# A change to a kernel

A Trainium2 kernel in raw Bass. Each change is traced through the code before it is run; then its result is given, and at the end why.

## The inputs

From the reference program:

~~~python
D_MODEL = 1024
BATCH = 1
SEQ = 256
DEPTH = 2
GRID_W = 64
CTX_LEN = 256
N_MIXERS = 3
NORM_EPS = 1e-6
CHUNK = 64
GLA_HEADS = 4
GLA_KEY = D_MODEL // 2
GLA_VAL = D_MODEL
GLA_DK = GLA_KEY // GLA_HEADS
GLA_DV = GLA_VAL // GLA_HEADS
GLA_RANK = 16
GLA_GATE_NORM = 16.0
GLA_IN = 2 * GLA_KEY + 2 * GLA_VAL + 2 * GLA_RANK
RW_HEAD = 64
RW_HEADS = D_MODEL // RW_HEAD
RW_DECAY_LORA = 64
RW_A_LORA = 64
RW_G_LORA = 160
RW_GN_EPS = 64e-5
MB_INNER = 2 * D_MODEL
MB_HEADDIM = 64
MB_HEADS = MB_INNER // MB_HEADDIM
MB_GROUPS = 4
MB_HPG = MB_HEADS // MB_GROUPS
MB_STATE = 128
MB_BC = MB_GROUPS * MB_STATE
MB_CONV_W = 5
MB_CONV_CH = MB_INNER + 2 * MB_BC
MB_IN = 2 * MB_INNER + 2 * MB_BC + 2 * MB_HEADS
D_FF = 2816
N_EXPERTS = 8
TOP_K = 2
D_FF_EXPERT = 3584
N_GLA = len(range(0, DEPTH, N_MIXERS))
N_RWKV = len(range(1, DEPTH, N_MIXERS))
N_MAMBA = len(range(2, DEPTH, N_MIXERS))
N_DENSE = len(range(0, DEPTH, 2))
N_MOE = len(range(1, DEPTH, 2))
~~~

The reference program's inputs, by name, type and shape:

~~~text
x: float32 [1, 256, 1024]
c: float32 [1, 1024]
ctx: float32 [1, 256, 1024]
c_ctx: float32 [1024]
mod_w: float32 [2, 1024, 6144]
mod_b: float32 [2, 6144]
norm_g: float32 [2, 4, 1024]
gla_w_in: float32 [1, 1024, 3104]
gla_w_g2: float32 [1, 2, 16, 512]
gla_b_g: float32 [1, 2, 512]
gla_norm_g: float32 [1, 256]
gla_w_out: float32 [1, 1024, 1024]
rw_mu: float32 [1, 6, 1024]
rw_w_rkv: float32 [1, 3, 1024, 1024]
rw_w_o: float32 [1, 1024, 1024]
rw_w0: float32 [1, 2, 1024]
rw_w1: float32 [1, 2, 1024, 64]
rw_w2: float32 [1, 2, 64, 1024]
rw_a0: float32 [1, 2, 1024]
rw_a1: float32 [1, 2, 1024, 64]
rw_a2: float32 [1, 2, 64, 1024]
rw_g1: float32 [1, 1024, 160]
rw_g2: float32 [1, 160, 1024]
rw_k_k: float32 [1, 1024]
rw_k_a: float32 [1, 1024]
rw_r_k: float32 [1, 16, 64]
rw_ln_g: float32 [1, 1024]
rw_ln_b: float32 [1, 1024]
mb_w_in: float32 [0, 1024, 5184]
mb_conv_w: float32 [0, 5, 3072]
mb_conv_b: float32 [0, 3072]
mb_dt_bias: float32 [0, 2, 32]
mb_a_log: float32 [0, 2, 32]
mb_d: float32 [0, 32]
mb_norm_g: float32 [0, 2048]
mb_w_out: float32 [0, 2048, 1024]
ff_w_gu: float32 [1, 1024, 5632]
ff_w_d: float32 [1, 2816, 1024]
moe_router: float32 [1, 1024, 8]
moe_w_gu: float32 [1, 8, 1024, 7168]
moe_w_d: float32 [1, 8, 3584, 1024]
~~~

## The kernel

This version passes the check below. Parts that the changes do not touch are left out, as marked.

~~~python
import concourse.bass as bass
from concourse import mybir
from contextlib import ExitStack
import itertools
import numpy as np
F32 = mybir.dt.float32
ALU = mybir.AluOpType
ACT = mybir.ActivationFunctionType
AX = mybir.AxisListType
P = 128
D = 1024
KT = D // P
SEG = 256
# ... lines 14 to 68 left out
NE, FE = 8, 3584
# ... lines 70 to 102 left out
def hybrid_backbone(nc, A, out):
    ctx = ExitStack()
    with ctx:
# ... lines 106 to 117 left out
        ident = sb("ident", P)
        ones = sb("ones", P)
# ... lines 120 to 126 left out
        banks = ctx.enter_context(nc.psum_tensor("banks", [P, 8 * 512], F32))
        ps = [banks[:, 512 * i:512 * i + 512] for i in range(8)]
        def at(off, *dims):
            n = 1
            for d in dims:
                n *= d
            assert off + n <= ARENA, (off, n)
            v = arena[:, off:off + n]
            if len(dims) == 2:
                return v.rearrange("p (a b) -> p a b", a=dims[0])
            if len(dims) == 3:
                return v.rearrange("p (a b c) -> p a b c", a=dims[0], b=dims[1])
            return v
# ... lines 140 to 183 left out
        WL, AL = at(24576, SEG), at(24832, SEG)
        LW1, LA1, LG1 = at(25088, KT, P), at(26112, KT, P), at(27136, KT, GRK)
        LW2, LA2 = at(28416, D), at(29440, D)
        G1 = at(30464, SEG)
        G2 = masks2[0:GRK - P, 0:SEG]
        LW1_LAT, LA1_LAT = (v.rearrange("p (k n) -> p k n", k=KT) for v in (sq, ntmp))
        LW2_LAT, LA2_LAT = at(22528, D), at(23552, D)
        LM = [[at(30720 + 64 * (2 * m + q), CH) for q in range(2)] for m in range(6)]
        STRICT = [at(30720 + 64 * (12 + q), CH) for q in range(2)]
        INCL = [at(30720 + 64 * (14 + q), CH) for q in range(2)]
        EYE2 = at(30720 + 64 * 16, CH)
        EYES = EYE2.unsqueeze(1).to_broadcast([P, HP, CH])
        HEAD_ONES = at(31808, P)
        KAM = at(31968, HP)
        def by_pair(v):
            return v.rearrange("p (a b) -> p a b", a=HP)
        scan_tiles = [by_pair(arena[:, 18432 + 512 * n:18432 + 512 * n + 512]) for n in range(22) if not 8 <= n < 12]
        scan_tiles += [by_pair(ring[:, 512 * n:512 * n + 512]) for n in range(RING * SLOT // 512)]
        def double(n):
            return ring[:, 512 * n:512 * n + 1024].rearrange("p (a b) -> p a b", a=HP)
        WORK = []
        ring_tiles, arena_tiles = scan_tiles[18:], scan_tiles[:18]
        RING_NAMES = ("S", "SL", "TT6", "S5")
        ARENA_NAMES = ("Bt0", "Bt1", "Kt", "Lak", "Mrb", "Mrk", "W", "SA", "R")
        for d in range(2):
            WORK.append({name: double(8 * d + 2 * n) for n, name in enumerate(("AI0", "AI1", "Z0", "ZT"))})
            WORK[d].update(zip(RING_NAMES, ring_tiles[16 + d::2]))
            WORK[d].update(zip(ARENA_NAMES, arena_tiles[d::2]))
            WORK[d]["ST"] = X[:, :, CH * d:CH * d + CH]
        V_TOK = [by_pair(std[:, :]), by_pair(rstd[:, :])] + [X[:, :, CH * (2 + n):CH * (2 + n) + CH] for n in range(2)]
        U1 = sqn[:, :].rearrange("p (c a b) -> p c a b", c=SC, a=HP)
        E3 = [at(25088, SC, HP, CH), at(28416, SC, HP, CH)]
        GW2A, GW2B = at(4096, D), at(5120, D)
        HEAD_SUM = chunk_reset[:, 0:HP * 2 * HP].rearrange("p (a b) -> p a b", a=HP)
        HEAD_SPREAD = at(6144, HP, P)
        HEAD_STD, HEAD_RSTD = at(7168, SEG), at(7424, SEG)
        O3 = at(8192, KT, SEG)
        H3 = at(2048, KT, SEG)
        HTM = at(4096, 2, D)
        XG = at(6144, KT, CAP)
        HX = at(7040, FE // P, CAP)
        SX = at(10176, GT_N, CAP)
        YS = at(10960, D)
        HID_TM = at(10176, BLOCK)
        PG = at(11984, 2, CAP)
        PW = at(12208, 2, CAP)
        PWT = at(12432, SEG)
        YA = at(12688, 2, D)
        GAIN_ROW, GAIN_DIAG = [std[:, :], rstd[:, :]], at(15600, KT, P)
# ... lines 233 to 238 stand in the diff
        TRI = at(15216, NE, NE)
        SLOTS = at(15280, P)
        BEFORE = at(15408, P)
        MX = at(15536, 2)
        OT = at(15600, 2, D)
        OVER, BELOW, COUNT = (masks2[:, 16 * n:16 * n + MORE_PARTS] for n in range(3))
        EXPERT = masks2[:, 48:48 + MORE_PARTS].bitcast(mybir.dt.int32)
        COUNTS, SORT_KEY, RANK, ORDER, CAP_ROW, EXCESS, PLACE_ROW = (at(16640 + NE * n, NE) for n in range(7))
        SORT_GT, SORT_EQ, HOT, HOT_TMP = (at(16704 + NE * NE * n, NE, NE) for n in range(4))
        RK_SORTED, CMB_EXPERT = at(16960, 2, NE), at(16976, 2, NE)
        more_i = masks2[:, 64:64 + 2 * MORE_ITEMS + 1].bitcast(mybir.dt.int32)
        MORE_ON, MORE_PART = masks2[:, 96:96 + MORE_ITEMS], masks2[:, 112:112 + MORE_ITEMS]
        PICK = masks2[:, 128:128 + MORE_ITEMS * MORE_PARTS].rearrange("p (a b) -> p a b", a=MORE_ITEMS)
        def unit_places(w_o):
            places = [at(off, UNIT_SLOT) for off in (0, 17664, 19712, 25856, 27904)]
            places += [ring[:, SLOT * (c % RING):SLOT * (c % RING) + SLOT] for c in (w_o + 4, w_o + 5)]
            places += [at(29952, UNIT_SLOT)]
            places += [ring[:, SLOT * (c % RING):SLOT * (c % RING) + SLOT] for c in range(w_o, w_o + 4)]
            return places + [at(off, UNIT_SLOT) for off in (21760, 23808, 2048)] + [sqn[:, :]]
        AFTER_GATE, AFTER_W_O, AFTER_TURN = 7, 8, 14
        def unit_number(n, kind, u):
            return UNITS * n + PLACE_IN_NEED[kind, u]
        def unit_view(kind, u, i):
            cols = 2 * GCOLS if kind == "gu" else 2 * D
            return unit_slots[i][:, 0:cols].rearrange("p (k n) -> p k n", k=2)
        def unit_slot(n, kind, u, first):
            return (unit_number(n, kind, u) if first else PLACE_IN_NEED[kind, u]) % UNIT_RING
        def unit_landed(n, kind, u, first):
            place = PLACE_IN_NEED[kind, u]
            if first:
                return 16 * (unit_number(n, kind, u) // UNIT_RING + 1)
            per_item = len(range(place % UNIT_RING, UNITS, UNIT_RING))
            before = UNITS * NE // UNIT_RING - per_item * NE
            return 16 * (before + place // UNIT_RING + 1) + 16 * per_item * n
        def unit_done(n, kind, u):
            return unit_number(n, kind, u) + 1
        S = {n: sem(n) for n in (
            "x_in vec_in small_in consts zeroed "
            "ff_mm x_t x_t_out vec_t vec_out csil csil_zero mod_mm mod_copy mod_sel mod_add mod_out "
            "sq_ready sq_used std_ready nt_ready h_ready post_done "
            "pj pj_out gla_prep_v gla_prep_s kd_t kd_t_out "
            "att att_out att_m sup snew sinter y_out fn_sq fn_ss fn_std fn_done "
            "ff_sil ff_hid ffd ffo ffd_out "
            "rw_small lora_in mix_ready k_sq kn_mm kn_max kn_sqrt kn_rcp kn_done masks1 "
            "sums kam rates e3 e2 keys_b ident_a ident_z vt vt_out st_zero u_ready head_sets b_mm b_out ln_b mean_mm mean_sub var_sq var_mm var_std var_rcp spread gate_mm o_in "
            "h_tm h_tm_out rt_in logits ex_out sel pos route pg xg xg_out sil hid_tm hid_t hh pwt pwt_out yd_out sc sc_out res_t res_out gain_diag gain_mm gain_out fin_ss fin_ms fin_std unit_used "
            "v_chain s_chain p_chain out_c stored").split()}
        def mod(layer, j, k, sg):
            c = 96 * layer + 2 * (8 * j + k) + (1 - sg)
# ... lines 288 to 367 left out
        chunks, frees, first = [], [], {}
# ... lines 369 to 392 left out
        for half in range(2):
# ... lines 394 to 439 left out
        def _(sp):
# ... lines 441 to 481 left out
            def slot_given_up(i):
# ... lines 483 to 486 left out
                elif i == AFTER_TURN:
                    sp.wait_ge(S["h_tm"], 4)
# ... lines 489 to 513 left out
        def _(pool):
            g = nc.gpsimd
            n = [0]
            def link(ins):
                n[0] += 1
                ins.then_inc(S["p_chain"], 1)
                pool.wait_ge(S["p_chain"], n[0])
            g.memset(csil[0][:, :, :], 0.0).then_inc(S["csil_zero"], 1)
            link(g.memset(ident[:, :], 0.0))
            g.affine_select(out=ident[:, :], in_=ident[:, :], compare_op=ALU.not_equal, fill=1.0, base=0,
                            pattern=[[-1, P]], channel_multiplier=1).then_inc(S["consts"], 1)
            g.memset(ones[:, :], 1.0).then_inc(S["consts"], 1)
            link(g.memset(chunk_reset[:, :], 1.0))
            g.memset(chunk_reset[:, ::CH], 0.0).then_inc(S["consts"], 1)
# ... lines 528 to 531 left out
            g.affine_select(out=mask_fwd[:, :], in_=mask_fwd[:, :], compare_op=ALU.is_ge, fill=0.0, base=0,
                            pattern=[[1, P]], channel_multiplier=-1).then_inc(S["consts"], 1)
            g.affine_select(out=mask_bwd[:, :], in_=mask_bwd[:, :], compare_op=ALU.is_ge, fill=0.0, base=0,
                            pattern=[[-1, P]], channel_multiplier=1).then_inc(S["consts"], 1)
            pool.wait_ge(S["consts"], 5)
            link(g.memset(mask_fwd[0:CH, CH:P], 0.0))
            g.memset(mask_bwd[CH:P, 0:CH], 0.0).then_inc(S["consts"], 1)
# ... lines 539 to 597 left out
            pool.dma_start(RT[:, :, :], A["moe_router"][0].rearrange("(k p) n -> p k n", p=P)).then_inc(S["rt_in"], 16)
# ... lines 599 to 607 left out
            g.affine_select(out=TRI[:, :, :], in_=TRI[:, :, :], compare_op=ALU.is_gt, fill=0.0, base=0,
                            pattern=[[1, NE], [-1, NE]], channel_multiplier=0).then_inc(S["consts"], 1)
            g.affine_select(out=BEFORE[:, :], in_=BEFORE[:, :], compare_op=ALU.is_gt, fill=0.0, base=0,
                            pattern=[[1, P]], channel_multiplier=-1).then_inc(S["consts"], 1)
            g.iota(SLOTS[:, :], pattern=[[1, P]], base=0, channel_multiplier=0, allow_small_or_imprecise_dtypes=True).then_inc(S["consts"], 1)
# ... lines 613 to 615 left out
            ins.then_inc(S["consts"], 1)
        @block.tensor
        def _(pe):
            T = nc.tensor
            def stat(n, k, width, bank=7):
                pe.wait_ge(S["sq_ready"], KT * n + k + 1)
                T.matmul(ps[bank][:, 0:width], ones[:, :], sq[:, (k % 2) * TOK:(k % 2) * TOK + width],
# ... lines 623 to 626 left out
            pe.wait_ge(S["consts"], 6)
            pe.wait_ge(S["vec_in"], 16 * sum(len(p) for p in PACKS))
            for n, pack in enumerate(PACKS):
                rows = sum(r for _, r in pack)
                T.transpose(ps[6][:, n * P:n * P + rows], packs[0:rows, n, :], ident[0:rows, 0:rows]).then_inc(S["vec_t"], 1)
            pe.wait_ge(S["x_in"], 32)
            for k in range(KT):
                if k >= 6:
                    pe.wait_ge(S["x_t_out"], k - 5)
                for t in range(4):
                    ins = T.transpose(ps[k % 6][:, t * P:t * P + P], x_tm[:, t, k * P:k * P + P], ident[:, :])
# ... lines 638 to 649 left out
            def mod_select(r, bank):
                pe.wait_ge(S["mod_copy"], r + 1)
                pick = ident[:, :].rearrange("p (j b) -> p j b", b=32)[:, :, 0:2]
# ... lines 653 to 658 left out
            for r in range(KT):
                mod_step(0, r, ps[6])
                for k in (2 * r, 2 * r + 1) if r < KT // 2 else ():
                    pe.wait_ge(S["sq_ready"], k + 1)
                    T.matmul(ps[7][:, 0:TOK], ones[:, :], sq[:, (k % 2) * TOK:(k % 2) * TOK + TOK],
# ... lines 664 to 686 left out
            project(first["gla_k"], H, TOK, 2, first_k=lambda k: pe.wait_ge(S["h_ready"], k + 1))
# ... lines 688 to 701 left out
            def keys_by_token(d):
                pe.wait_ge(S["gla_prep_v"], 5 * d + 5)
                for t in range(4):
# ... lines 705 to 707 left out
                    for h in range(GH):
                        ins = T.transpose(ps[6 + n % 2][:, h * P:h * P + P], E[:, h, t * P:t * P + P], ident[:, :])
# ... lines 710 to 738 left out
            def head_sums(h):
                for vt in range(2):
                    pe.wait_ge(S["fn_sq"], 2 * h + vt + 1)
                    T.matmul(head_sum_bank(h)[:, :], ones[:, :], sq[:, vt * TOK:vt * TOK + TOK],
# ... lines 743 to 814 left out
            for q in range(FQ):
# ... lines 816 to 822 left out
                ff_product("p1", q, "b", quarter(q, 0, 0), H2[:, 0:4, 0:SEG], True,
                           None if q else lambda k: pe.wait_ge(S["h_ready"], KT + k + 1))
                ff_product("p2", q, "a", quarter(q, 0, 1), H2[:, 4:8, 0:SEG], True,
                           None if q else lambda k: pe.wait_ge(S["h_ready"], KT + k + 5))
# ... lines 827 to 1022 left out
                    scan(sg, i)
            for d in range(2):
                pe.wait_ge(dv_s[d], DVS.before(1, SC))
            def mean(p):
                T.matmul(in_chunks(mean_bank(p)), HEAD_ONES[:, :], YY[:, :, p, :], start=True, stop=True).then_inc(S["mean_mm"], 1)
            def gate(p):
                T.matmul(gate_bank(p), GW2A[:, p * P:p * P + P], G1[:, :], start=True, stop=False, skip_group_check=True)
                T.matmul(gate_bank(p), GW2B[0:GRK - P, p * P:p * P + P], G2, start=False, stop=True,
                         skip_group_check=True).then_inc(S["gate_mm"], 1)
            for p in range(HP):
                mean(p)
            for p in range(HP):
                pe.wait_ge(S["u_ready"], p + 1)
                T.matmul(in_chunks(bonus_bank(p)), HEAD_ONES[:, :], U1[:, :, p, :], start=True, stop=True).then_inc(S["b_mm"], 1)
            pe.wait_ge(S["head_sets"], 2)
            pe.wait_ge(S["mean_sub"], 2)
            for p in range(HP):
                pe.wait_ge(S["var_sq"], p + 1)
                T.matmul(ps[2][0:2 * HP, 0:SEG], HEAD_SUM[:, p, :], sq[:, SEG * (p % 4):SEG * (p % 4) + SEG],
                         start=(p == 0), stop=(p == HP - 1)).then_inc(S["var_mm"], 1)
            pe.wait_ge(S["rw_small"], 16 * 3)
            pe.wait_ge(S["mean_sub"], HP)
            pe.wait_ge(S["b_out"], HP)
            for p in range(6):
                if p == 4:
                    pe.wait_ge(S["var_std"], 1)
                gate(p)
            pe.wait_ge(S["head_sets"], 3)
            pe.wait_ge(S["var_rcp"], 1)
            for p in range(HP):
                T.matmul(spread_bank(p), HEAD_SPREAD[0:2 * HP, p, :], HEAD_RSTD[0:2 * HP, :], start=True,
                         stop=True).then_inc(S["spread"], 1)
            assert tile[0] % 6 == 3
            for i in range(4):
                arrived(pe, first["rw_o"] + i)
                w = slot(first["rw_o"] + i, KT)
                for j in range(2):
                    b = next_bank()
                    if 2 * i + j >= 2:
                        stat(7, 2 * i + j - 2, SEG)
                    for k in range(KT):
                        if i + j == 0:
                            pe.wait_ge(S["o_in"], k + 1)
                            if k == 2:
                                gate(6)
                                gate(7)
                        ins = T.matmul(by_chunk(b), w[:, k, j * P:j * P + P], YY[:, :, k, :],
                                       start=(k == 0), stop=(k == KT - 1))
                    ins.then_inc(S["pj"], 1)
            stat(7, 6, SEG)
# ... lines 1073 to 1099 stand in the diff
            T.matmul(ps[5][:, NE:2 * NE], BEFORE[:, :], SEL[:, 1, :], start=False, stop=True)
# ... lines 1101 to 1111 stand in the diff
                    pe.wait_ge(S["pwt_out"], n)
                    pe.wait_ge(S["sc_out"], 4 * n)
                else:
                    pe.wait_ge(S["sc_out"], 4 * n + q - 1)
                t, h = q // 2, q % 2
                rows = slots_at(h, cap)
                T.matmul(ps[4 + h][:, :], PWT[rows, t * P:t * P + P], YS[rows, 512 * h:512 * h + 512],
                         start=True, stop=True).then_inc(S["sc"], 1)
            def turned_products(half, kp, w):
                for kk in range(2):
                    for h in range(2):
                        ins = T.matmul(ps[2 * half][slots_at(h, CH), 0:BLOCK], XG[:, 2 * kp + kk, 0:CH],
                                       w[:, kk, BLOCK * h:BLOCK * h + BLOCK], start=(kp == 0 and kk == 0),
                                       stop=(kp == 3 and kk == 1), skip_group_check=True)
                return ins
            def turn_back(n, g):
                pe.wait_ge(S["hid_tm"], light_groups(n) + g + 1)
                tiles = list(turned_tiles())
                half = len(tiles) // 2
                for c, h, col, rows in [x for ab in zip(tiles[:half], tiles[half:]) for x in ab]:
                    ins = T.matmul(turned_at(c, h)[rows, :], HID_TM[slots_at(h, CH), col:col + rows.stop - rows.start],
                                   ident[slots_at(h, CH), slots_at(h, CH)], start=True, stop=True, skip_group_check=True)
                ins.then_inc(S["hid_t"], 1)
            def item(n, first, cap=CAP, cap_before=CAP):
                pe.wait_ge(S["pg"], 4 * n + 2)
                pe.wait_ge(S["pwt_out"], n)
                pe.wait_ge(S["sc_out"], 4 * n if first else 4 * n + 4)
                for q in range(2):
                    for k in range(4 * q, 4 * q + 4):
                        for t in range(2):
                            ins = T.matmul(ps[4 + q][:, (k % 4) * CAP:(k % 4) * CAP + cap], HTM[:, t, k * P:k * P + P],
                                           PG[:, t, 0:cap], start=(t == 0), stop=(t == 1))
# ... lines 1144 to 1152 stand in the diff
                        i = unit_slot(n, "wd", u, first)
                        pe.wait_ge(unit_in[i], unit_landed(n, "wd", u, first))
                        pe.wait_ge(S["hh"], 2 * GROUPS * n + 2 * g + 2)
                        w = unit_view("wd", u, i)
                        for k in range(2):
                            for h in range(2):
                                ins = T.matmul(ps[6 + h][slots_at(h, cap), :], HX[:, 2 * u + k, 0:cap], w[:, k, 512 * h:512 * h + 512],
                                               start=(u == 0 and k == 0), stop=(u == WD_UNITS - 1 and k == 1))
                        ins.then_inc(S["unit_used"], 1)
                for g in range(GROUPS):
                    for half in range(2):
                        if half and g:
                            down_units(g - 1)
                        pe.wait_ge(S["sil" if half == 0 else "hh"], 2 * GROUPS * n + 2 * g)
                        for kp in range(4):
                            u = 8 * g + 4 * half + kp
                            i = unit_slot(n, "gu", u, first)
                            pe.wait_ge(unit_in[i], unit_landed(n, "gu", u, first))
                            if g == 0 and half == 0 and kp % 2 == 0:
                                pe.wait_ge(S["xg_out"], 2 * n + kp // 2 + 1)
                            w = unit_view("gu", u, i)
                            if light:
                                ins = turned_products(half, kp, w)
                            for c, kk in [(c, kk) for c in range(0 if light else GT_N) for kk in range(2)]:
                                bank = ps[2 * half + c // 4]
                                for h in range(2):
                                    ins = T.matmul(bank[CH * h:CH * h + CH, (c % 4) * CAP:(c % 4) * CAP + cap],
                                                   w[:, kk, c * P + CH * h:c * P + CH * h + CH], XG[:, 2 * kp + kk, 0:cap],
                                                   start=(kp == 0 and kk == 0 and c % 4 == 0), stop=(kp == 3 and kk == 1),
                                                   skip_group_check=True)
                            ins.then_inc(S["unit_used"], 1)
                            if light and g and u % 8 == 0:
                                turn_back(n, g - 1)
                    if first:
                        scatter(n, g, cap_before)
                pe.wait_ge(S["sc_out"], 4 * n + 3)
                pe.wait_ge(S["pg"], 4 * n + 4)
                for t in range(2):
                    ins = T.transpose(ps[4][0:cap, t * P:t * P + P], PW[:, t, 0:cap], ident[:, :])
                    if cap == CH:
                        ins = T.matmul(ps[4][slots_at(1, cap), t * P:t * P + P], PW[:, t, 0:cap], ident[:, :],
                                       start=True, stop=True, skip_group_check=True)
                ins.then_inc(S["pwt"], 1)
                down_units(GROUPS - 1)
            for n in range(NE):
                item(n, True, CAPS[n], CAPS[max(n - 1, 0)])
            for q in range(4):
                scatter(NE, q, CAPS[NE - 1])
            def more(x, n):
                item(n, False)
# ... lines 1203 to 1206 left out
        def _(act):
            C = nc.scalar
            n_link = [0]
            def link(ins):
                n_link[0] += 1
                ins.then_inc(S["s_chain"], 1)
                act.wait_ge(S["s_chain"], n_link[0])
# ... lines 1214 to 1229 left out
            def modulate(m, dst, layer, sub, segs, src=None):
                for k in range(KT):
# ... lines 1232 to 1236 left out
                    ins.then_inc(S["h_ready"], 1)
            for k in range(KT):
                act.wait_ge(S["x_t"], k + 1)
                C.copy(X[:, k, :], ps[k % 6][:, :]).then_inc(S["x_t_out"], 1)
# ... lines 1241 to 1291 left out
            for h in range(GH):
                act.wait_ge(S["sinter"], 2 * (NCH - 1) * (h + 1))
                for vt in range(2):
                    C.copy(Y1[:, 2 * h + vt, :], ps[2 + vt][:, :]).then_inc(S["y_out"], 1)
# ... lines 1296 to 1309 left out
            def ff_keep(n, q, after, reader):
# ... lines 1311 to 1313 left out
                C.copy(ff_kept(n, q), ff_bank("b", q)).then_inc(S["ff_sil"], 1)
# ... lines 1315 to 1318 left out
            act.wait_ge(S["h_ready"], 2 * KT)
# ... lines 1320 to 1332 left out
            def down_half(half, n):
                for b in range(4):
                    act.wait_ge(S["ffo"], 4 * half + b + 1)
                    C.copy(O2[half][:, 2 * b:2 * b + 2, :],
# ... lines 1337 to 1355 left out
            def segment(sg):
# ... lines 1357 to 1398 left out
                if sg:
# ... lines 1400 to 1403 left out
                    C.copy(mod_rows[5], ps[6][:, :]).then_inc(S["mod_copy"], 1)
# ... lines 1405 to 1408 left out
            def scan(lat, i):
                w = WORK
                g = SC * lat + i
                def level_out(l):
                    for d in range(2):
                        act.wait_ge(zv_s[d], ZVS.value(lat, i, f"S{l + 1}" if l < 4 else "S5b"))
                        half = slice(0 if l < 4 else CH, 2 * CH)
                        C.copy(w[d]["ZT"][:, :, half], scan_banks(d, 0)[:, :, half]).then_inc(za_s[d], 1)
                level_out(0)
                for d in range(2):
                    act.wait_ge(pe_s[d], PES.value(lat, i, "PK"))
                    C.copy(w[d]["Kt"], scan_banks(d, 1)[:, :, CH:2 * CH]).then_inc(ac_s[d], 1)
                level_out(1)
                if i < 2:
                    for d in range(2):
                        act.wait_ge(S["vt"], 4 * lat + 2 * i + d + 1)
                        C.copy(V_TOK[i if d == 0 else SC - 1 - i], scan_banks(d, 1)[:, :, 0:CH]).then_inc(S["vt_out"], 1)
# ... lines 1426 to 1429 left out
                    C.activation(w[d]["W"], scan_banks(d, 1)[:, :, 0:CH], ACT.Copy, scale=-1.0).then_inc(ac_s[d], 1)
                level_out(4)
                for d in range(2):
                    act.wait_ge(lv_s[d], LVS.value(lat, i, "L5"))
                    act.wait_ge(pe_s[d], PES.before(lat, i))
                    C.activation(w[d]["TT6"], scan_banks(d, 1)[:, :, 0:CH], ACT.Copy, scale=-1.0).then_inc(za_s[d], 1)
                for d in range(2):
                    act.wait_ge(pe_s[d], PES.value(lat, i, "SA"))
                    C.copy(w[d]["SA"], scan_banks(d, 1)[:, :, 0:CH]).then_inc(ac_s[d], 1)
                if i < SC - 1:
                    removal_turned(g + 1)
            def removal_turned(g):
                for d in range(2):
                    act.wait_ge(zv_s[d], ZVS.value(g // SC, g % SC, "Z0a"))
                    C.copy(WORK[d][f"Bt{g % 2}"], scan_banks(d, 0)[:, :, CH:2 * CH]).then_inc(bt_act[d], 1)
            def identities():
                for d in range(2):
                    C.copy(WORK[d]["AI0"][:, :, CH:2 * CH], EYES).then_inc(S["ident_a"], 1)
                for d in range(2):
                    C.copy(WORK[d]["Z0"][:, :, CH:2 * CH], EYES).then_inc(S["ident_z"], 1)
                for d in range(2):
                    C.activation(WORK[d]["S5"], EYES, ACT.Copy, scale=-1.0).then_inc(S["ident_z"], 1)
                for d in range(2):
                    C.copy(WORK[d]["AI1"][:, :, CH:2 * CH], EYES).then_inc(S["ident_z"], 1)
            for sg in range(2):
                segment(sg)
                identities()
                removal_turned(SC * sg)
                for i in range(SC):
                    scan(sg, i)
                for d in range(2):
                    act.wait_ge(dv_s[d], DVS.before(sg, SC))
            for p in range(HP):
                act.wait_ge(S["mean_sub"], p + 1)
                act.wait_ge(S["b_mm"], HP)
                if p >= 4:
                    act.wait_ge(S["var_mm"], p - 3)
                C.activation(in_chunks(sq[:, SEG * (p % 4):SEG * (p % 4) + SEG]), pairs(YY, p), ACT.Square).then_inc(S["var_sq"], 1)
            act.wait_ge(S["var_mm"], HP)
            C.activation(HEAD_STD[0:2 * HP, :], ps[2][0:2 * HP, 0:SEG], ACT.Sqrt, scale=1.0 / CH, bias=64e-5).then_inc(S["var_std"], 1)
            for p in range(HP):
                act.wait_ge(S["b_out"], p + 1)
                col = VEC["rw_ln_b"] + p
                C.activation(pairs(VT, p), pairs(VT, p), ACT.Identity, bias=vecs[:, col:col + 1]).then_inc(S["ln_b"], 1)
            for k in range(KT):
                empty(O3[:, k, :], width=SEG)
                act.wait_ge(S["pj_out"], tile[0])
                square(7, k, O3[:, k, :], SEG)
            root(7, SEG)
            norm_stats(8, X[:, :, tok_cols(1)], SEG, 3 * KT)
# ... lines 1480 to 1486 stand in the diff
                t, h = q // 2, q % 2
# ... lines 1488 to 1496 stand in the diff
                    rows = slice(0, P) if whole else slots_at(h, CAPS[max(n - 1, 0)])
                    C.copy(YS[rows, 512 * h:512 * h + 512], ps[6 + h][rows, :]).then_inc(S["yd_out"], 1)
            def slots(bank, tiles, cap):
                return bank[:, 0:tiles * CAP].rearrange("p (a b) -> p a b", a=tiles)[:, :, 0:cap]
            def item(n, first, cap):
# ... lines 1502 to 1507 stand in the diff
                    if first and cap == CH:
                        C.activation(HID_TM, ps[0][:, 0:BLOCK], ACT.Silu).then_inc(S["sil"], 2)
                        continue
                    C.activation(SX[:, 0:4, 0:cap], slots(ps[0], 4, cap), ACT.Silu).then_inc(S["sil"], 1)
                    C.activation(SX[:, 4:7, 0:cap], slots(ps[1], 3, cap), ACT.Silu).then_inc(S["sil"], 1)
                act.wait_ge(S["pwt"], n + 1)
                rows = slice(0, P if cap == CH else cap)
                C.copy(PWT[rows, :], ps[4][rows, 0:SEG]).then_inc(S["pwt_out"], 1)
            for n in range(NE):
                down_out(n, False)
                item(n, True, CAPS[n])
            def more(x, n):
                down_out(n, True)
                item(n, False, CAP)
            items = second_items(act, more)
            down_out(items, True)
            for t in range(2):
                for h in range(2):
                    act.wait_ge(S["sc_out"], 4 * items + 2 * t + h + 1)
                    C.activation(ntmp[:, 512 * h:512 * h + 512], YA[:, t, 512 * h:512 * h + 512], ACT.Square,
                                 scale=D ** -0.5, accum_out=SS[:, t, h:h + 1]).then_inc(S["fin_ss"], 1)
                    act.wait_ge(S["fin_ss"], 2 * t + h + 1)
            for t in range(2):
                act.wait_ge(S["fin_ms"], t + 1)
                C.activation(FIN_STD[:, t:t + 1], MEAN_SQ[:, t:t + 1], ACT.Sqrt, bias=EPS).then_inc(S["fin_std"], 1)
        @block.vector
        def _(dve):
            Vv = nc.vector
            n_link = [0]
            def link(ins):
                n_link[0] += 1
                ins.then_inc(S["v_chain"], 1)
                dve.wait_ge(S["v_chain"], n_link[0])
            def get_rstd(n, width, ready="std_ready"):
                dve.wait_ge(S[ready], n + 1)
                link(Vv.reciprocal(rstd[:, 0:width], std[:, 0:width]))
            def normalise(n, m, src, width):
                get_rstd(n, width)
                for k in range(KT):
                    if KT * m + k >= 2:
                        dve.wait_ge(S["h_ready"], KT * m + k - 1)
                    Vv.tensor_tensor(ntmp[:, (k % 2) * TOK:(k % 2) * TOK + width], src[:, k, :], rstd[:, 0:width],
                                     ALU.mult).then_inc(S["nt_ready"], 1)
            def post(n, src, width, layer, sub, segs):
                get_rstd(n, width)
                for k in range(KT):
                    link(Vv.tensor_tensor(src[:, k, :], src[:, k, :], rstd[:, 0:width], ALU.mult))
                    for q, sg in enumerate(segs):
                        cols = tok_cols(sg)
                        ins = Vv.scalar_tensor_tensor(X[:, k, cols], src[:, k, q * SEG:(q + 1) * SEG],
# ... lines 1558 to 1725 left out
            dve.wait_ge(S["h_ready"], 2 * KT)
# ... lines 1727 to 1781 left out
            def segment(sg):
                if sg == 0:
                    normalise(4, 2, X[:, :, tok_cols(0)], SEG)
                dve.wait_ge(S["h_ready"], KT * (3 + sg))
# ... lines 1786 to 1906 left out
                Vv.tensor_tensor(w["S"], src, over(LM[l][d]), ALU.mult).then_inc(zv_s[d], 1)
# ... lines 1908 to 1963 left out
                        y = pick(YY, d, i)
                        Vv.tensor_tensor(y, y, scan_banks(d, 1)[:, :, 0:CH], ALU.add).then_inc(dv_s[d], 1)
                        if i < SC - 1:
                            reading(d, g + 1)
                for d in range(2):
                    st = w[d]["ST"]
                    dve.wait_ge(pe_s[d], PES.value(lat, i, "U"))
                    Vv.tensor_tensor(st, st, scan_banks(d, 1)[:, :, 0:CH], ALU.add).then_inc(dv_s[d], 1)
                    last = CH - 1 if d == 0 else 0
                    dve.wait_ge(dv_s[d], DVS.value(lat, i, "U"))
                    Vv.tensor_tensor(st, st, pick(SG[d], d, g)[:, :, last:last + 1].to_broadcast([P, HP, CH]), ALU.mult).then_inc(dv_s[d], 1)
            for sg in range(2):
                segment(sg)
                if sg:
                    fronts(1)
                dve.wait_ge(S["pj_out"], PROJ_END[sg])
                dve.wait_ge(S["keys_b"], 4 * (sg + 1))
                if sg:
                    for d in range(2):
                        reading(d, SC)
                if sg:
                    for p in range(HP):
                        u, k = U1[:, :, p, :], VEC["rw_r_k"] + p
                        Vv.scalar_tensor_tensor(u, u, vecs[:, k:k + 1], RR[:, :, p, :], ALU.mult, ALU.mult).then_inc(S["u_ready"], 1)
                start(SC * sg)
                if sg:
                    link(Vv.memset(YY[:, :, :, :], 0.0))
                for i in range(SC):
                    scan(sg, i)
            for d in range(2):
                dve.wait_ge(dv_s[d], DVS.before(1, SC))
            for p in range(HP):
                dve.wait_ge(S["mean_mm"], 2 * (p // 2) + 2)
                Vv.scalar_tensor_tensor(YY[:, :, p, :], in_chunks(mean_bank(p)), -1.0 / CH, YY[:, :, p, :],
                                        ALU.mult, ALU.add).then_inc(S["mean_sub"], 1)
            for p in range(HP):
                dve.wait_ge(S["b_mm"], 2 * (p // 2) + 2)
                Vv.tensor_tensor(VT[:, :, p, :], VT[:, :, p, :], in_chunks(bonus_bank(p)), ALU.mult).then_inc(S["b_out"], 1)
            dve.wait_ge(S["var_std"], 1)
            Vv.reciprocal(HEAD_RSTD[0:2 * HP, :], HEAD_STD[0:2 * HP, :]).then_inc(S["var_rcp"], 1)
            for p in range(HP):
                y, gc = YY[:, :, p, :], VEC["rw_ln_g"] + p
                dve.wait_ge(S["spread"], 2 * (p // 2) + 2)
                link(Vv.scalar_tensor_tensor(y, y, vecs[:, gc:gc + 1], in_chunks(spread_bank(p)), ALU.mult, ALU.mult))
                dve.wait_ge(S["ln_b"], p + 1)
                link(Vv.tensor_tensor(y, y, VT[:, :, p, :], ALU.add))
                dve.wait_ge(S["gate_mm"], 2 * (p // 2) + 2)
                Vv.tensor_tensor(y, y, in_chunks(gate_bank(p)), ALU.mult).then_inc(S["o_in"], 1)
            post(7, O3, SEG, 1, 0, (1,))
            normalise(8, 4, X[:, :, tok_cols(1)], SEG)
# ... lines 2014 to 2021 stand in the diff
                link(Vv.tensor_tensor(GT[:, t, :, :], other, mine, ALU.is_gt))
                link(Vv.tensor_tensor(EQ[:, t, :, :], other, mine, ALU.is_equal))
                link(Vv.tensor_tensor(EQ[:, t, :, :], EQ[:, t, :, :], TRI[:, :, :], ALU.mult))
                link(Vv.tensor_tensor(GT[:, t, :, :], GT[:, t, :, :], EQ[:, t, :, :], ALU.add))
                link(Vv.reduce_sum(SEL[:, t, :], GT[:, t, :, :], axis=AX.X))
                link(Vv.reduce_max(MX[:, t:t + 1], LOG[:, t, :], axis=AX.X))
            for t in range(2):
                ins = Vv.tensor_scalar(EXL[:, t, :], LOG[:, t, :], MX[:, t:t + 1], None, ALU.subtract)
            ins.then_inc(S["sel"], 1)
            Vv.tensor_scalar(SEL[:, :, :], SEL[:, :, :], 1.5, None, ALU.is_lt).then_inc(S["sel"], 1)
            dve.wait_ge(S["pos"], 1)
            link(Vv.scalar_tensor_tensor(RK0[:, :, :], ps[5][:, 0:2 * NE].rearrange("p (a b) -> p a b", a=2), 1.0,
                                         SEL[:, :, :], ALU.add, ALU.mult))
            link(Vv.tensor_scalar(RK[:, :, 0:1], RK0[:, :, 0:1], -1.0, None, ALU.add))
            link(Vv.tensor_copy(COUNTS, ps[5][:, 2 * NE:3 * NE]))
            def gather_slots(pos, cap):
                for t in range(2):
                    Vv.tensor_scalar(PG[:, t, 0:cap], SLOTS[:, 0:cap], pos[t], None, ALU.is_equal).then_inc(S["pg"], 1)
            def scatter_slots(pos, wt, cap):
                for t in range(2):
                    Vv.tensor_scalar(PW[:, t, 0:cap], SLOTS[:, 0:cap], pos[t], wt[t], ALU.is_equal, ALU.mult).then_inc(S["pg"], 1)
            def slots_of(pos, wt, cap):
                gather_slots(pos, cap)
                scatter_slots(pos, wt, cap)
            gather_slots([RK[:, t, 0:1] for t in range(2)], CAPS[0])
            dve.wait_ge(S["ex_out"], 1)
            link(Vv.tensor_tensor(EXL[:, :, :], SEL[:, :, :], EXL[:, :, :], ALU.mult))
            link(Vv.reduce_sum(MX[:, :], EXL[:, :, :], axis=AX.X))
            link(Vv.reciprocal(MX[:, :], MX[:, :]))
            link(Vv.tensor_tensor(CMB_EXPERT[:, :, :], EXL[:, :, :], MX[:, :].unsqueeze(2).to_broadcast([P, 2, NE]), ALU.mult))
            scatter_slots([RK[:, t, 0:1] for t in range(2)], [CMB_EXPERT[:, t, 0:1] for t in range(2)], CAPS[0])
            by_rank, by_expert = PLACE_ROW.unsqueeze(2).to_broadcast([P, NE, NE]), SLOTS[:, 0:NE].unsqueeze(1).to_broadcast([P, NE, NE])
            def sorted_by_rank(dst, v):
                link(Vv.tensor_tensor(HOT_TMP, HOT, v, ALU.mult))
                link(Vv.reduce_sum(dst, HOT_TMP, axis=AX.X))
            link(Vv.tensor_copy(SORT_KEY, COUNTS))
            link(Vv.memset(SORT_KEY[:, 0:1], 2.0 * SEG))
            mine = SORT_KEY.unsqueeze(2).to_broadcast([P, NE, NE])
            other = SORT_KEY.unsqueeze(1).to_broadcast([P, NE, NE])
            link(Vv.tensor_tensor(SORT_GT, other, mine, ALU.is_gt))
            link(Vv.tensor_tensor(SORT_EQ, other, mine, ALU.is_equal))
            link(Vv.tensor_tensor(SORT_EQ, SORT_EQ, TRI[:, :, :], ALU.mult))
            link(Vv.tensor_tensor(SORT_GT, SORT_GT, SORT_EQ, ALU.add))
            link(Vv.reduce_sum(RANK, SORT_GT, axis=AX.X))
            link(Vv.tensor_tensor(HOT, RANK.unsqueeze(1).to_broadcast([P, NE, NE]), by_rank, ALU.is_equal))
            sorted_by_rank(ORDER, by_expert)
            sorted_by_rank(EXCESS, COUNTS.unsqueeze(1).to_broadcast([P, NE, NE]))
            for t in range(2):
                sorted_by_rank(RK_SORTED[:, t, :], RK0[:, t, :].unsqueeze(1).to_broadcast([P, NE, NE]))
                sorted_by_rank(CMB[:, t, 0:NE], CMB_EXPERT[:, t, :].unsqueeze(1).to_broadcast([P, NE, NE]))
# ... lines 2072 to 2139 left out
            dve.wait_ge(S["gain_out"], 2)
            dve.wait_ge(S["res_out"], 4)
            def gained(q):
                cols = slice(512 * (q % 2), 512 * (q % 2) + 512)
                dve.wait_ge(S["sc_out"], 4 * items + q + 1)
                link(Vv.tensor_tensor(HTM[:, q // 2, cols], YA[:, q // 2, cols], GAIN_ROW[q % 2], ALU.mult))
# ... lines 2146 to 2151 left out
            def residual(t):
                for h in range(2):
                    Vv.scalar_tensor_tensor(OT[:, t, 512 * h:512 * h + 512].rearrange("p (k c) -> p k c", k=2),
                                            HTM[:, t, 512 * h:512 * h + 512].rearrange("p (k c) -> p k c", k=2),
# ... lines 2156 to 2187 left out
~~~

## The check

Each version is built for the chip and then run in the instruction-level simulator with its race detector on. The run must end, and the outputs must be finite and agree with the reference within bounds. A version can fail by a data race, a semaphore race, a deadlock, NaN or inf, wrong values, a read of memory that it has not written, or a refusal by the build. The simulator fills memory that was never written with NaN and refuses most reads of bytes that still belong to an earlier tile.

## Change 1, to the kernel above

~~~diff
--- before.py
+++ after.py
@@ -233,6 +233,7 @@
         X_TM = X[:, :, 0:SEG].rearrange("p (t k) c -> p t k c", t=2)
         SS, MEAN_SQ, FIN_STD, FIN_RSTD = at(15552, 2, 2), at(15560, 2), at(15568, 2), at(15576, 2)
         RT = at(14736, KT, NE)
+        LOG_T = at(9472, SEG)[0:NE, :]
         LOG, SEL, EXL, RK0 = (at(14800 + 16 * n, 2, NE) for n in range(4))
         CMB, RK = (at(14864 + 16 * PARTS * n, 2, PARTS * NE) for n in range(2))
         GT, EQ = at(14960, 2, NE, NE), at(15088, 2, NE, NE)
@@ -1073,27 +1074,39 @@
             stat(7, 7, SEG)
             pe.wait_ge(S["pj_out"], tile[0])
             norm_stats(8, SEG)
+            def token_bank(t, half):
+                return ps[6 + half] if t == 0 else ps[half]
+            def turn_tokens(t, k):
+                return T.transpose(token_bank(t, k // 4)[:, (k % 4) * P:(k % 4) * P + P],
+                                   H3[:, k, t * P:t * P + P], ident[:, :])
             pe.wait_ge(S["post_done"], 4 * KT)
+            pe.wait_ge(S["consts"], 10)
+            pe.wait_ge(S["rt_in"], 16)
+            for k in range(KT):
+                pe.wait_ge(S["h_ready"], 4 * KT + k + 1)
+                ins = T.matmul(ps[4][0:NE, 0:SEG], RT[:, k, :], H3[:, k, :], start=(k == 0), stop=(k == KT - 1))
+                if k < 4:
+                    for t in range(2):
+                        turned = turn_tokens(t, k)
+                        if k == 3:
+                            turned.then_inc(S["h_tm"], 1)
+            ins.then_inc(S["logits"], 1)
+            for k in range(4, KT):
+                turned = turn_tokens(0, k)
+            turned.then_inc(S["h_tm"], 1)
+            pe.wait_ge(S["logits"], 2)
+            for t in range(2):
+                ins = T.transpose(ps[5][:, t * NE:t * NE + NE], LOG_T[:, t * P:t * P + P], ident[0:NE, 0:NE])
+            ins.then_inc(S["logits"], 1)
+            for k in range(4, KT):
+                turned = turn_tokens(1, k)
+            turned.then_inc(S["h_tm"], 1)
+            pe.wait_ge(S["h_tm_out"], 4)
             for q in range(4):
                 for k in range(4 * (q % 2), 4 * (q % 2) + 4):
                     ins = T.transpose(ps[q][:, (k % 4) * P:(k % 4) * P + P],
                                       X[:, k, SEG + q // 2 * P:SEG + q // 2 * P + P], ident[:, :])
                 ins.then_inc(S["res_t"], 1)
-            pe.wait_ge(S["h_ready"], 5 * KT)
-            pe.wait_ge(S["consts"], 10)
-            pe.wait_ge(S["rt_in"], 16)
-            for t in range(2):
-                for k in range(KT):
-                    ins = T.matmul(ps[4][:, t * NE:t * NE + NE], H3[:, k, t * P:t * P + P], RT[:, k, :],
-                                   start=(k == 0), stop=(k == KT - 1))
-            ins.then_inc(S["logits"], 1)
-            for q in range(4):
-                if q >= 2:
-                    pe.wait_ge(S["h_tm_out"], q - 1)
-                for k in range(4 * (q % 2), 4 * (q % 2) + 4):
-                    ins = T.transpose(ps[6 + q % 2][:, (k % 4) * P:(k % 4) * P + P],
-                                      H3[:, k, q // 2 * P:q // 2 * P + P], ident[:, :])
-                ins.then_inc(S["h_tm"], 1)
             pe.wait_ge(S["sel"], 2)
             T.matmul(ps[5][:, 0:NE], BEFORE[:, :], SEL[:, 0, :], start=True, stop=True)
             T.matmul(ps[5][:, NE:2 * NE], ones[:, :], SEL[:, 0, :], start=True, stop=False)
@@ -1101,11 +1114,11 @@
             for t in range(2):
                 ins = T.matmul(ps[5][:, 2 * NE:3 * NE], ones[:, :], SEL[:, t, :], start=(t == 0), stop=(t == 1))
             ins.then_inc(S["pos"], 1)
-            pe.wait_ge(S["gain_diag"], 1)
-            for h in range(2):
-                pe.wait_ge(S["h_tm_out"], h + 3)
-                T.matmul(ps[6 + h][:, :], ones[:, :], GAIN_DIAG[:, 4 * h:4 * h + 4, :],
-                         start=True, stop=True).then_inc(S["gain_mm"], 1)
+            def gain_row():
+                pe.wait_ge(S["gain_diag"], 1)
+                for h in range(2):
+                    T.matmul(ps[6 + h][:, :], ones[:, :], GAIN_DIAG[:, 4 * h:4 * h + 4, :],
+                             start=True, stop=True).then_inc(S["gain_mm"], 1)
             def scatter(n, q, cap):
                 if q < 2:
                     pe.wait_ge(S["yd_out"], 2 * n + 2)
@@ -1144,9 +1157,11 @@
                     ins.then_inc(S["xg"], 1)
                 light = first and cap == CH
                 if first and n == 0:
+                    gain_row()
                     pe.wait_ge(S["res_out"], 4)
-                    pe.wait_ge(S["gain_out"], 2)
                 def down_units(g):
+                    if first and n == 0 and g == 0:
+                        pe.wait_ge(S["gain_out"], 2)
                     if light and g == GROUPS - 1:
                         turn_back(n, g)
                     for u in GROUP_DOWN[g]:
@@ -1480,7 +1495,8 @@
             modulate(4, H3, 1, 1, (1,))
             for n in range(4):
                 act.wait_ge(S["h_tm"], n + 1)
-                C.copy(HTM[:, n // 2, 512 * (n % 2):512 * (n % 2) + 512], ps[6 + n % 2][:, :]).then_inc(S["h_tm_out"], 1)
+                t, half = n % 2, n // 2
+                C.copy(HTM[:, t, 512 * half:512 * half + 512], (ps[6 + half] if t == 0 else ps[half])[:, :]).then_inc(S["h_tm_out"], 1)
             act.wait_ge(S["sel"], 1)
             C.activation(EXL[:, :, :], EXL[:, :, :], ACT.Exp).then_inc(S["ex_out"], 1)
             for q in range(4):
@@ -1488,9 +1504,6 @@
                 act.wait_ge(S["res_t"], q + 1)
                 C.copy(X_TM[:, t, 2 * h:2 * h + 2, :],
                        ps[q][:, :].rearrange("p (k c) -> p k c", k=2)).then_inc(S["res_out"], 1)
-            for h in range(2):
-                act.wait_ge(S["gain_mm"], h + 1)
-                C.copy(GAIN_ROW[h], ps[6 + h][:, :]).then_inc(S["gain_out"], 1)
             def down_out(n, whole):
                 act.wait_ge(S["unit_used"], UNITS * n)
                 for h in range(2):
@@ -1502,6 +1515,9 @@
                 for q in range(2):
                     act.wait_ge(S["xg"], 2 * n + q + 1)
                     C.copy(XG[:, 4 * q:4 * q + 4, 0:cap], slots(ps[4 + q], 4, cap)).then_inc(S["xg_out"], 1)
+                for h in range(2 if first and n == 0 else 0):
+                    act.wait_ge(S["gain_mm"], h + 1)
+                    C.copy(GAIN_ROW[h], ps[6 + h][:, :]).then_inc(S["gain_out"], 1)
                 for g in range(GROUPS):
                     act.wait_ge(S["unit_used"], unit_done(n, "gu", 8 * g + 3))
                     act.wait_ge(S["hh"], 2 * GROUPS * n + 2 * g)
@@ -2014,8 +2030,10 @@
             Vv.tensor_tensor(GAIN_DIAG[:, :, :], ident[:, :].unsqueeze(1).to_broadcast([P, KT, P]),
                              gain[:, 112:128:2].unsqueeze(2).to_broadcast([P, KT, P]), ALU.mult).then_inc(S["gain_diag"], 1)
             dve.wait_ge(S["logits"], 1)
+            Vv.tensor_copy(LOG_T, ps[4][0:NE, 0:SEG]).then_inc(S["logits"], 1)
+            dve.wait_ge(S["logits"], 3)
             dve.wait_ge(S["consts"], 10)
-            link(Vv.tensor_copy(LOG[:, :, :], ps[4][:, 0:2 * NE].rearrange("p (a b) -> p a b", a=2)))
+            link(Vv.tensor_copy(LOG[:, :, :], ps[5][:, 0:2 * NE].rearrange("p (a b) -> p a b", a=2)))
             for t in range(2):
                 mine = LOG[:, t, :].unsqueeze(2).to_broadcast([P, NE, NE])
                 other = LOG[:, t, :].unsqueeze(1).to_broadcast([P, NE, NE])
~~~

### Trace

1. The diff, hunk by hunk:
   - Layout: `LOG_T` at arena 9472..9728, rows 0:8.
   - PE router: logits become [8,256] in ps[4], taken per k. H3 transposes go to ps[6]/ps[7] for t=0 and ps[0]/ps[1] for t=1. LOG_T is turned into ps[5]. `h_tm_out` 4 is awaited before the res transposes. `logits` now counts to 3.
   - PE gain: two matmuls into ps[6], ps[7] become `gain_row()`, and the wait `h_tm_out, h + 3` is gone.
   - PE item: `gain_row()` is called after the `xg` matmuls of item 0, and the `gain_out` wait moves into `down_units(0)`.
   - ACT: h_tm copies take their new banks. The GAIN_ROW copies leave the place before `down_out` and enter `item` 0 after the XG copies.
   - DVE: ps[4] is copied to LOG_T (`logits` +1), `logits` 3 is awaited, and LOG is read from ps[5].

2. Does LOG_T clobber live data? It lies on O3 tile k=5 (8192+5*256=9472) and inside HX (7040..10176). DVE's `post(7, O3, ...)` reads O3 before the LOG_T copy. PE also waits `post_done, 4 * KT` before the logits matmuls whose increment releases the copy. HX is only needed after routing, which depends on `logits` 3. No printed unit place covers 9472. Its bytes are free here.

3. Logits matmul: lhsT is RT[:,k,:] [128,8], rhs is H3[:,k,:] [128,256], output is ps[4][0:8,0:256]. It is legal and fits one bank. For k=0 PE waits `h_ready` 33, for k=3 36, for k=7 40, and 40 equals the old 5*KT. The transposes between go to banks 6 and 0, so no `start` touches bank 4's open group. After k=7 `ins` is still the matmul, so `logits` becomes 1 at the true end of the sum.

4. Can different increments meet a `logits` wait? The value 1 comes from PE. DVE waits for 1, copies, and makes 2. PE waits for 2, transposes [8,128] slices against ident[0:8,0:8], and makes 3. DVE waits for 3. Each increment follows the previous one causally, so every value has one source.

5. h_tm order. At k=3 the t=0 transpose gives 1 (ps[6]) and t=1 gives 2 (ps[0]). Then t=0 k=4..7 gives 3 (ps[7]) and t=1 k=4..7 gives 4 (ps[1]). ACT with n=0,1,2,3 has (t,half) = (0,0),(1,0),(0,1),(1,1), so it reads ps[6], ps[0], ps[7], ps[1]. The columns 512*half match k//4. SP's `wait_ge(S["h_tm"], 4)` for the slot over H3 still follows the last H3 read. The Trainium skill's TensorE page states that matmuls complete in program order, so the logits reads are covered too.

6. Were those banks free beforehand? Banks 0 to 5 are drained by `pj_out, tile[0]`. The gate and spread readers finish before `o_in` 8, which PE awaited. Bank 7 held the norm sums; ACT reads them before the `h_ready` 40 that gates its transposes. Bank 6 is gated by `h_ready` 33. The res transposes overwrite ps[0] and ps[1] only after `h_tm_out` 4. All of these have a closing wait.

7. Bank 5: DVE reads LOG from it, then produces `sel`. PE's `BEFORE` matmul waits `sel` 2. Bank 4: DVE's LOG_T copy is followed on DVE by the chain leading to `pg`, which PE awaits before the XG matmuls. Both hold. The position of `rt_in` and `consts` 10 is now earlier; Pool's waits ahead of them are partly left out, and nothing printed makes Pool depend on the later PE work.

8. Gain banks: who touches ps[6] and ps[7] around the moved block? On ACT, after the four res copies, `for n in range(NE): down_out(n, False)` runs first with n=0. It waits `unit_used` >= 0, which is met at once. It then runs `C.copy(YS[rows, 512 * h:512 * h + 512], ps[6 + h][rows, :])` for h=0,1. No `if n` guards it, so item 0 really has a read of ps[6] and ps[7] before its `item` call.

9. In the old order ACT waited `gain_mm` 1 and 2 ahead of this read, so both gain matmuls were complete. The next PE write of those banks, in `down_units(0)`, waits for `hh`, which needs ACT's later Silu work. The read was ordered on both sides. The removed lines carried that `gain_mm` wait.

10. In the new order ACT's sequence is: h_tm copies, `sel` 1, Exp, res copies, the YS reads of ps[6]/ps[7], `xg` waits and XG copies, then `gain_mm`. PE's sequence in item 0 is: `pg` 2, `pwt_out` 0, `sc_out` 0, XG matmuls into ps[4], ps[5], `gain_row()` with `gain_diag` 1, and the writes of ps[6], ps[7]. Does any wait carry ACT's YS reads to PE before those writes?
    - `h_tm_out` 4 covers only the H copies, which are earlier on ACT.
    - `pg` 2 comes from DVE's `gather_slots`, issued after `pos` and before `ex_out`, so it holds nothing from ACT past the H copies.
    - `pwt_out` 0 and `sc_out` 0 are met at once.
    - `gain_diag` 1 is DVE's, from before routing.
    - `res_out` 4 stands after `gain_row()`, and even it would precede the YS copies.
    - `yd_out`, the increment those copies make, is awaited only in `scatter`, after group 0.

11. Does the other direction order them, with the gain write first? ACT's YS reads wait on nothing from `gain_mm` or `xg`. Neither direction has an edge. After `sel`, ACT has Exp, four 512-column copies and two YS copies, while PE needs the `pos` matmuls, a few DVE ops and 16 XG matmuls. The spans are of like size, so an overlap is plausible in time too. The PSUM page of the Trainium skill says a TensorE write and a ScalarE read in one bank and quadrant at once raise PSUM_COLLISION.

12. The rest of the gain path: `down_units(0)` is first called at g=1, half 1, and waits `gain_out` 2 before overwriting ps[6]/ps[7]. ACT's GAIN_ROW copies come before its group loop, so no cycle forms. std and rstd are idle after normalise(8), and GAIN_DIAG at 15600..16624 is overwritten only by the late OT. These are sound.

13. Weighing: addresses, counts and shapes of the router rewrite agree, and no deadlock appears. One fault remains: the gain matmuls write ps[6] and ps[7] with nothing ordering them against ACT's `down_out(0, False)` reads. A detector working from synchronisation finds it on every schedule. Values alone might survive, since YS for item 0 holds leftover data either way. The forecast is a data race on banks 6 and 7.

Verdict before the run: it fails with a data race (chance of passing: 5 in 100).

### Result

The version failed with a data race.

~~~text
PsumBankConflict: PSUM bank conflict (core 0): PE WRITE(banks) and the earlier Activation READ(banks) both use PSUM bank 6, partitions 0-31, and nothing orders them: the earlier instruction is Activation instruction #732 and engine PE is only synchronized with Activation instructions through #726.
Prior Instruction I-17830 : ACT TensorCopy wait:S[unit_used]>=0 out=[dt.float32@ring_arena_set+23248:[[44288, 64], [1, 512]]] in=[dt.float32@banks_set+3072:[[4096, 64], [1, 512]]]  update:S[yd_out]++1
Current Instruction I-11007 :  PE Matmult wait:S[gain_diag]>=1 out=[dt.float32@banks_set+3072:[[4096, 128], [1, 512]]] in=[dt.float32@ring_arena_set+27888:[[44288, 128], [1, 512]], dt.float32@ones_set:[[128, 128], [1, 128]]] start_tensor_calc=True stop_tensor_calc=True tile_size=(128, 128) tile_position=(0, 0)  update:S[gain_mm]++1
~~~

## Trying a fix

Step 10 found this. Activation #732 is the first YS copy of `down_out(0, False)`, reading bank 6; PE's write is the first matmul of `gain_row()`, synchronized only through #726. PE must await `yd_out` 2 there, which also covers bank 7's copy.

~~~diff
--- before.py
+++ after.py
@@ -1117,4 +1117,5 @@
             def gain_row():
                 pe.wait_ge(S["gain_diag"], 1)
+                pe.wait_ge(S["yd_out"], 2)
                 for h in range(2):
                     T.matmul(ps[6 + h][:, :], ones[:, :], GAIN_DIAG[:, 4 * h:4 * h + 4, :],
~~~

`yd_out` reaches 2 when both YS copies have finished, and ACT makes them before its `xg` and `gain_mm` waits, so no cycle forms. The next `yd_out` increments need item 0's `unit_used` count, hence come after this wait. YS takes finite token data in place of gain data. What remains is a fault in left-out lines that the first one hid, for example in the earlier bank reuse; that risk looks small. Chance of passing: 88 in 100.

The patched version passed the check.

The run confirms that with `yd_out` 2 awaited, bank 6 no longer conflicts and no cycle or wrong value appears in the simulator; the patched version was not run on a chip. It cures the fault, for bank 7 too by the same loop over h. It gives up the overlap of the gain matmuls with ACT's two YS copies and with the Exp and res copies ahead of them, and keeps the whole change. That no left-out line hid a second fault was the forecast's estimate.

## Why change 1 failed

The deciding rule is on the PSUM page of the Trainium skill: two engines that share a bank and quadrant must be ordered, whatever the data is worth. Before the change, ACT's waits for `gain_mm` 1 and 2 stood ahead of `down_out(0, False)` and ordered the gain writes before these reads. On a chip, an overlap raises `PSUM_COLLISION` (status 1004) and can corrupt the read, so it is exposed whenever timing overlaps them; not run.

The trace in hindsight. The forecast before the first run was right. Steps 8 to 10 decided it, and they hold: the unguarded call for n = 0, the lost `gain_mm` wait, and the list of PE waits that carry nothing from ACT past `h_tm_out` 4. The message names bank 6 alone; bank 7 follows from the loop over h. The patched version's pass settles the doubts about the router rewrite in steps 2 to 7 and the cycle question in step 12 for the simulator only. Step 6 leans partly on `project` and bank helpers that are left out, and step 11's comparison of spans is an estimate, not timed. The trace named no second fault, and the patched version showed none.

To carry over. When a PSUM producer and the consumer's wait for it are moved past other code, list every access, read or write, that an engine other than the producer's makes to those banks in between, including a first-trip read whose wait is for 0, and find the wait that orders each against the moved write.
